# First activation chunk of the later FFN layers rounded on the Vector engine, and one more gate tile in the opening FFN step

A Trainium2 kernel in raw Bass, reviewed for correctness before it was run.

## The reference

~~~python
import jax, jax.numpy as jnp
from jax import lax
import numpy as np
D_MODEL = 1024
BATCH = 1
SEQ = 256
DEPTH = 2
GRID_W = 64
N_META = 16
HEAD_DIM = 64
N_Q_HEADS = D_MODEL // HEAD_DIM
N_KV_HEADS = 4
GROUP = N_Q_HEADS // N_KV_HEADS
QKV_WIDTH = (N_Q_HEADS + 2 * N_KV_HEADS) * HEAD_DIM
Q_BLOCK = 128
ROPE_AXIS = HEAD_DIM // 2
ROPE_THETA = 10000.0
D_RNN = D_MODEL
N_RG_BLOCKS = 4
RG_BW = D_RNN // N_RG_BLOCKS
CONV_W = 4
CONV_LEFT = 2
RG_C = 8.0
D_FF = 2816
N_ATTN = (DEPTH + 1) // 2
N_REC = DEPTH // 2
NORM_EPS = 1e-6
kernel_name = "hybrid_gqa_rglru_macaron_encoder"
def rms_norm(x, g):
    xf = x.astype(jnp.float32)
    y = xf * lax.rsqrt(jnp.mean(xf * xf, axis=-1, keepdims=True) + NORM_EPS)
    return (y * g.astype(jnp.float32)).astype(x.dtype)
def swiglu(x, w_in, w_out):
    h = x @ w_in
    return (jax.nn.silu(h[..., :D_FF]) * h[..., D_FF:]) @ w_out
def axial_rope_tables(n_tok):
    rows = n_tok // GRID_W
    row = jnp.repeat(jnp.arange(rows, dtype=jnp.float32), GRID_W)
    col = jnp.tile(jnp.arange(GRID_W, dtype=jnp.float32), rows)
    zeros = jnp.zeros((N_META,), jnp.float32)
    row = jnp.concatenate([zeros, row])
    col = jnp.concatenate([zeros, col])
    inv = 1.0 / (ROPE_THETA ** (jnp.arange(0, ROPE_AXIS, 2, dtype=jnp.float32) / ROPE_AXIS))
    theta = jnp.concatenate([row[:, None] * inv, col[:, None] * inv], axis=-1)
    return jnp.cos(theta), jnp.sin(theta)
def apply_rope(x, cos, sin):
    shape = (1, cos.shape[0]) + (1,) * (x.ndim - 3) + (ROPE_AXIS,)
    c = cos.reshape(shape).astype(x.dtype)
    s = sin.reshape(shape).astype(x.dtype)
    x1, x2 = x[..., :ROPE_AXIS], x[..., ROPE_AXIS:]
    return jnp.concatenate([x1 * c - x2 * s, x1 * s + x2 * c], axis=-1)
def attention_mixer(x, w_qkv, q_gain, k_gain, w_o, cos, sin):
    B, L, _ = x.shape
    qkv = x @ w_qkv
    q = qkv[..., :N_Q_HEADS * HEAD_DIM].reshape(B, L, N_KV_HEADS, GROUP, HEAD_DIM)
    k = qkv[..., N_Q_HEADS * HEAD_DIM:(N_Q_HEADS + N_KV_HEADS) * HEAD_DIM].reshape(B, L, N_KV_HEADS, HEAD_DIM)
    v = qkv[..., (N_Q_HEADS + N_KV_HEADS) * HEAD_DIM:].reshape(B, L, N_KV_HEADS, HEAD_DIM)
    q = apply_rope(rms_norm(q, q_gain), cos, sin) * (HEAD_DIM ** -0.5)
    k = apply_rope(rms_norm(k, k_gain), cos, sin)
    def attend(qb):
        s = jnp.einsum('bqhgd,bkhd->bhgqk', qb, k).astype(jnp.float32)
        p = jax.nn.softmax(s, axis=-1).astype(v.dtype)
        return jnp.einsum('bhgqk,bkhd->bqhgd', p, v)
    o_meta = attend(q[:, :N_META])
    n_real = L - N_META
    n_blk = n_real // Q_BLOCK
    qr = q[:, N_META:].reshape(B, n_blk, Q_BLOCK, N_KV_HEADS, GROUP, HEAD_DIM).swapaxes(0, 1)
    o_real = lax.map(attend, qr).swapaxes(0, 1).reshape(B, n_real, N_KV_HEADS, GROUP, HEAD_DIM)
    o = jnp.concatenate([o_meta, o_real], axis=1).reshape(B, L, N_Q_HEADS * HEAD_DIM)
    return o @ w_o
def _lin_combine(left, right):
    a1, b1 = left
    a2, b2 = right
    return a1 * a2, a2 * b1 + b2
def recurrent_mixer(x, w_in, conv_w, conv_b, gate_w, gate_b, lam, w_out):
    B, L, _ = x.shape
    u = x @ w_in
    gate = jax.nn.gelu(u[..., :D_RNN])
    xr = u[..., D_RNN:]
    xp = jnp.pad(xr, ((0, 0), (CONV_LEFT, CONV_W - 1 - CONV_LEFT), (0, 0)))
    xc = conv_b + sum(xp[:, j:j + L] * conv_w[j] for j in range(CONV_W))
    xb = xc.reshape(B, L, N_RG_BLOCKS, RG_BW)
    g = jnp.einsum('blhi,dghij->dgblhj', xb, gate_w).reshape(2, 2, B, L, D_RNN)
    g = jax.nn.sigmoid((g + gate_b[:, :, None, None, :]).astype(jnp.float32))
    r, i = g[:, 0], g[:, 1]
    log_a = -RG_C * r * jax.nn.softplus(-lam.astype(jnp.float32))[:, None, None, :]
    a = jnp.exp(log_a)
    b = jnp.sqrt(-jnp.expm1(2.0 * log_a)) * i * xc.astype(jnp.float32)[None]
    _, h_f = lax.associative_scan(_lin_combine, (a[0], b[0]), axis=1)
    _, h_b = lax.associative_scan(_lin_combine, (a[1], b[1]), axis=1, reverse=True)
    y = (h_f + h_b).astype(x.dtype) * gate
    return y @ w_out
def setup_inputs(seed: int = 0) -> dict:
    key = jax.random.key(seed)
    ks = jax.random.split(key, 20)
    nrm = lambda k, shape, fan_in: jax.random.normal(k, shape, jnp.float32) * (fan_in ** -0.5)
    a0 = jax.random.uniform(ks[14], (N_REC, 2, D_RNN), jnp.float32, 0.9, 0.999)
    return {
        "x": jax.random.normal(ks[0], (BATCH, SEQ, D_MODEL), jnp.float32),
        "meta_tokens": jax.random.normal(ks[1], (N_META, D_MODEL), jnp.float32),
        "norm_gains": 1.0 + 0.05 * jax.random.normal(ks[2], (DEPTH, 6, D_MODEL), jnp.float32),
        "ffn_w_in": nrm(ks[3], (DEPTH, 2, D_MODEL, 2 * D_FF), D_MODEL),
        "ffn_w_out": nrm(ks[4], (DEPTH, 2, D_FF, D_MODEL), D_FF),
        "attn_w_qkv": nrm(ks[5], (N_ATTN, D_MODEL, QKV_WIDTH), D_MODEL),
        "attn_q_gain": 1.0 + 0.05 * jax.random.normal(ks[6], (N_ATTN, HEAD_DIM), jnp.float32),
        "attn_k_gain": 1.0 + 0.05 * jax.random.normal(ks[7], (N_ATTN, HEAD_DIM), jnp.float32),
        "attn_w_o": nrm(ks[8], (N_ATTN, N_Q_HEADS * HEAD_DIM, D_MODEL), N_Q_HEADS * HEAD_DIM),
        "rec_w_in": nrm(ks[9], (N_REC, D_MODEL, 2 * D_RNN), D_MODEL),
        "rec_conv_w": nrm(ks[10], (N_REC, CONV_W, D_RNN), CONV_W),
        "rec_conv_b": 0.01 * jax.random.normal(ks[11], (N_REC, D_RNN), jnp.float32),
        "rec_gate_w": nrm(ks[12], (N_REC, 2, 2, N_RG_BLOCKS, RG_BW, RG_BW), RG_BW),
        "rec_gate_b": 0.01 * jax.random.normal(ks[13], (N_REC, 2, 2, D_RNN), jnp.float32),
        "rec_lambda": jnp.log(a0) - jnp.log1p(-a0),
        "rec_w_out": nrm(ks[15], (N_REC, D_RNN, D_MODEL), D_RNN),
    }
def reference(x, meta_tokens, norm_gains, ffn_w_in, ffn_w_out, attn_w_qkv, attn_q_gain,
              attn_k_gain, attn_w_o, rec_w_in, rec_conv_w, rec_conv_b, rec_gate_w,
              rec_gate_b, rec_lambda, rec_w_out):
    B, n_tok, _ = x.shape
    h = jnp.concatenate([jnp.broadcast_to(meta_tokens.astype(x.dtype)[None], (B, N_META, D_MODEL)), x], axis=1)
    cos, sin = axial_rope_tables(n_tok)
    for layer in range(DEPTH):
        g = norm_gains[layer]
        h = h + 0.5 * rms_norm(swiglu(rms_norm(h, g[0]), ffn_w_in[layer, 0], ffn_w_out[layer, 0]), g[1])
        hn = rms_norm(h, g[2])
        if layer % 2 == 0:
            j = layer // 2
            m = attention_mixer(hn, attn_w_qkv[j], attn_q_gain[j], attn_k_gain[j], attn_w_o[j], cos, sin)
        else:
            j = layer // 2
            m = recurrent_mixer(hn, rec_w_in[j], rec_conv_w[j], rec_conv_b[j], rec_gate_w[j],
                                rec_gate_b[j], rec_lambda[j], rec_w_out[j])
        h = h + rms_norm(m, g[3])
        h = h + 0.5 * rms_norm(swiglu(rms_norm(h, g[4]), ffn_w_in[layer, 1], ffn_w_out[layer, 1]), g[5])
    return h[:, N_META:]
_drawn_inputs = setup_inputs
def setup_inputs(seed=0):
    import zlib
    import numpy as np
    out = dict(_drawn_inputs(seed))
    spreads = {}
    factors = {'rec_conv_b': 4.296, 'rec_gate_b': 34.252}
    for name, (base, spread) in spreads.items():
        noise = np.random.default_rng([zlib.crc32(name.encode()), seed]).standard_normal(out[name].shape)
        drawn = base * np.exp(spread * noise) if base else spread * noise
        out[name] = __import__('jax').numpy.asarray(drawn.astype(out[name].dtype))
    for name, factor in factors.items():
        out[name] = (out[name] * factor).astype(out[name].dtype)
    return out
~~~

## The kernel before

This version passed the check below.

Parts that the change does not touch are left out, as marked.

~~~python
from contextlib import ExitStack
import numpy as np
import concourse.bass as bass
from concourse import mybir
ALU = mybir.AluOpType
ACT = mybir.ActivationFunctionType
F32 = mybir.dt.float32
F32R = mybir.dt.float32r
AX_X = mybir.AxisListType.X
P = 128
D = 1024
KC = D // P
SEQ = 256
META = 16
L = SEQ + META
FF = 2816
FC = FF // P
HD = 64
NKV = 4
GROUP = 4
QT_N = D // P
KT_N = NKV * HD // P
TURNED = 6
QKT = KT_N + QT_N
CONVW = 4
CONVL = 2
NB = 4
GRID_W = 64
THETA = 10000.0
EPS = 1e-6
EPS_SCALE = float(np.sqrt(D // P * EPS))
WEIGHT_SLOTS = 4
UNIT_TILES = 16
OUT_K = (6, 6, 5, 5)
TOK = [(0, P), (P, P), (2 * P, L - 2 * P)]
KT = 96
KTOK = [0, KT, L - KT]
OVERLAP = 2 * KT - KTOK[2]
FFN_IN_UNITS = FC
FFN_OUT_UNITS = 4 * len(OUT_K)
FFN_UNITS = FFN_IN_UNITS + FFN_OUT_UNITS
U_QKV = FFN_UNITS
U_WO = U_QKV + 6
U_FFN = [0, U_WO + 4, U_WO + 4 + FFN_UNITS, 0]
U_REC = U_FFN[2] + FFN_UNITS
REC_ORDER = ["x0", "x1", "x2", "g0", "x3", "g1", "e0", "e1", "g2", "e2", "g3", "e3"]
U_ROUT = U_REC + len(REC_ORDER)
U_FFN[3] = U_ROUT + 4
LAST_K = (4, 4, 4, 4, 4, 2)
U_LAST = U_FFN[3] + FFN_IN_UNITS
UNITS = U_LAST + 2 * len(LAST_K)
BLOCKS_HELD = 3
ROUT_PLAN = [(c, 0, 4) for c in range(KC)] + [(c, 4, 6) for c in range(6)] + [(c, 6, 8) for c in range(6)] + [(6, 4, 8), (7, 4, 8)]
GAIN = lambda layer, i, c: (layer * 6 + i) * KC + c
V_CONVW, V_CONVB, V_GATEB, V_LAM, V_QG, V_KG = 0, 32, 40, 72, 88, 89
VB = 90
C_ID, C_ONES, C_BONES, C_ROT, C_COS, C_SIN = 0, P, P + 1, P + 3, 2 * P + 3, 2 * P + 3 + L
C_N = 2 * P + 3 + 2 * L
NPROJ = 6
WARM = 13
STEPS_S = 9
STEPS = NKV // 2 * STEPS_S
COLUMNS = 17
def first_tile(step):
    p, q = divmod(step, STEPS_S)
    return COLUMNS * p + max(0, 2 * q - 1)
# ... lines 67 to 79 left out
TURN = turning()
def pair_of(step):
    p, q = divmod(step, STEPS_S)
    tile, half = divmod(q - 1, 2)
# ... lines 84 to 87 left out
def factor_column(a):
    p, i = divmod(a, COLUMNS)
    return COLUMNS * p + (i - 1) % COLUMNS
def last_factor(step):
    p, q = divmod(step, STEPS_S)
    return 3 * (KT_N + 4 * p + (3 if q == 0 else (q - 1) // 2)) + 3
# ... lines 94 to 116 left out
def build(nc, x, meta, gains, ffn_in, ffn_out, w_qkv, q_gain, k_gain, w_o, rec_in, conv_w, conv_b,
          gate_w, gate_b, lam, rec_out, consts, out):
    ctx = ExitStack()
    with ctx:
        def sb(name, shape, dt=F32):
            return ctx.enter_context(nc.sbuf_tensor(name, shape, dt))
        def sem(name):
            return ctx.enter_context(nc.semaphore(name))
        h = sb("h", [P, KC, L])
        with nc.sbuf_tensor("rout_x", [P, 2, KC * L], F32) as rout_x:
# ... lines 127 to 129 left out
        with nc.sbuf_tensor("rout_w", [P, 2, WEIGHT_SLOTS, UNIT_TILES * P], F32) as rout_w:
# ... lines 131 to 164 left out
        with nc.sbuf_tensor("ah", [P, FC, L], F32R) as ah, nc.sbuf_tensor("al", [P, FC, L], F32R) as al:
            pass
        with nc.sbuf_tensor("tok_in", [P, 3, D], F32) as tok_in, nc.sbuf_tensor("vrow", [96, 2, P], F32) as vrow:
            pass
        with nc.sbuf_tensor("qt", [P, QT_N, L], F32) as qt, nc.sbuf_tensor("kd", [P, NKV, L], F32) as kd, \
                nc.sbuf_tensor("vt", [KT, 3, NKV * HD], F32) as vt, nc.sbuf_tensor("pt", [KT, 2, 3, GROUP, L], F32) as pt:
            pass
        with nc.sbuf_tensor("xc", [P, NB, 2, L], F32) as xc, nc.sbuf_tensor("gr", [P, BLOCKS_HELD, 2, 2, L], F32) as gr, \
                nc.sbuf_tensor("gi", [P, BLOCKS_HELD, 2, 2, L], F32) as gi, nc.sbuf_tensor("gw", [P, BLOCKS_HELD, 2, 2, L], F32) as gw:
            pass
        ctx.enter_context(nc.sbuf_tensor("region", [P, 2 * FC * L], F32))
        with nc.psum_tensor("score_odd", [P, 2, 512], F32) as score_odd, nc.psum_tensor("flipped", [P, 3, 512], F32) as flipped, \
                nc.psum_tensor("weighed", [P, 512], F32) as weighed, nc.psum_tensor("score_even", [P, 2, 512], F32) as score_even:
            pass
        bank = [ctx.enter_context(nc.psum_tensor(f"bank{i}", [P, 512], F32)) for i in range(8)]
        SUM_POST, SUM_PRE = bank[6], bank[7]
        SC = 384
        QSUM, ROTB, QSCALE = bank[5], bank[3], bank[6]
        U_VAL = U_QKV + 5
# ... lines 184 to 187 left out
        SCORE = (score_even, score_odd)
# ... lines 189 to 196 left out
        ys = tmp
        qt_row, qs_row = (v.rearrange("p c l -> p (c l)") for v in (qt[:, :, :], qs))
        def row_start(t):
            return t % 2 * (L + META)
        def row_parts(t):
            a = row_start(t)
            if t % 2:
                return (a, slice(0, 2 * P)), (a - META, slice(2 * P, L))
            return ((a, slice(0, L)),)
        h_tok, y_tok = (v[:, :, :].rearrange("p c l -> p (c l)")[:, 0:2 * D].rearrange("p (t c) -> p t c", t=2) for v in (mg, tmp))
        last_gain = prow[:, :, :].rearrange("p c l -> p (c l)")[:, 0:D]
        junk = pad[:, :, :].rearrange("p c l -> p (c l)")[:, 0:D // 2]
        s_in, s_vec = sem("gains_landed"), sem("vectors_landed")
        table_loaded, warm_set = sem("table_loaded"), sem("warm_set")
        s_rope = sem("rotary_tables_landed")
        s_xin = [sem("left_tokens_landed"), sem("right_tokens_landed")]
        first_landed = sem("first_half_landed")
        landed = [sem(f"landed{i}") for i in range(WEIGHT_SLOTS)]
        wh_ready, w_ready, out_unit_used = sem("wh_ready"), sem("w_ready"), sem("out_unit_used")
        vecs_t, x_trans = sem("vecs_transposed"), sem("x_transposed")
        lam_a, lam_v = sem("lambda_act"), sem("lambda_dve")
        h_ready, xh_ready, x_ready = sem("h_ready"), sem("xh_ready"), sem("x_ready")
        hsq_ready, hacc_step, pre_sum, pre_root, rc_ready, r_spread, r_ready = (sem(n) for n in (
            "hsq_ready", "hacc_step", "pre_sum", "pre_root", "rc_ready", "r_spread", "r_ready"))
        gu_done, gate_scaled, silu_done, up_scaled, a_full, ah_ready, a_ready = (sem(n) for n in (
# ... lines 222 to 230 left out
        rout_landed = [sem(f"rout_landed{i}") for i in range(4)]
        g_done, sig_done, exp_done, tanh_done, rec_step, root_done, ix_done, b_done, scan_done, ysum_done = (sem(n) for n in (
            "g_done", "sig_done", "exp_done", "tanh_done", "rec_step", "root_done", "ix_done", "b_done", "scan_done", "ysum_done"))
        e_done, e_scaled, gelu_done, y_full = (sem(n) for n in ("e_done", "e_scaled", "gelu_done", "y_full"))
        s_out, s_gain = sem("out_stored"), sem("last_gain_landed")
        h_turned, h_turned_copied = sem("h_turned"), sem("h_turned_copied")
        last_unit_used, y_done, y_squared, y_sum, y_root, y_gained = (sem(n) for n in (
            "last_unit_used", "y_done", "y_squared", "y_sum", "y_root", "y_gained"))
        y_factor, out_ready = sem("y_factor"), [sem("out_ready0"), sem("out_ready1")]
        vec_ready = sem("vec_ready")
        norm_q_sum, norm_q_root, norm_q_ready, shift_ready, rest_doubled = (sem(n) for n in (
            "norm_q_sum", "norm_q_root", "norm_q_ready", "shift_ready", "rest_doubled"))
        s_vin, wh_half, w_half = (sem(n) for n in ("norm_gains_landed", "wh_half", "w_half"))
        landed_at, count = [], [0] * WEIGHT_SLOTS
        for u in range(UNITS):
            if U_ROUT <= u < U_FFN[3]:
                landed_at.append(None)
                continue
            gates = U_REC <= u < U_ROUT and REC_ORDER[u - U_REC][0] == "g"
            count[u % WEIGHT_SLOTS] += 64 if gates else 16
            landed_at.append(count[u % WEIGHT_SLOTS])
        def slot(u):
            return u % WEIGHT_SLOTS
        E0_SLOT = slot(U_REC + REC_ORDER.index("e0"))
        ROUT_W = (rout_w[:, 0, E0_SLOT, :], rout_w[:, 1, E0_SLOT, :], rout_x[:, 0, 0:UNIT_TILES * P], rout_x[:, 1, 0:UNIT_TILES * P])
        ROUT_BANKS = (0, 1, 4, 5)
# ... lines 257 to 259 left out
        FFN_OF_PROJ = {0: 0, 2: 1, 3: 2, 5: 3}
        X_OF_FFN = (0, 2, 3, 5)
        PRE_GAIN = [(0, 0), (0, 2), (0, 4), (1, 0), (1, 2), (1, 4)]
        POST_GAIN = [(0, 1), (0, 3), (0, 5), (1, 1), (1, 3), (1, 5)]
        PROJ_BANKS = {n: ((4, 5), (0, 1), (0, 1), (2, 3)) if n in FFN_OF_PROJ else ((6, 7), (2, 3), (4, 5), (0, 1)) if n == 1 else ((0, 1), (2, 3), (4, 5), (0, 1))
# ... lines 265 to 267 left out
        ACC = 9
        def last_bank(half, t):
            return bank[(4, 2)[half] + t]
        def ffn_banks(m, n=0):
            if (m, n) == (3, 3):
                return (6, 1)
            return {0: (0, 1), 1: (2, 3), 2: (4, 5)}.get(m, (2, 3) if m % 2 == 0 else (0, 1))
        REC_BANKS = {"x0": bank[0:2], "x1": bank[2:4], "x2": bank[4:6], "x3": bank[2:4],
                     "e0": bank[4:6], "e1": bank[2:4], "e2": bank[4:6], "e3": bank[2:4]}
        GATE_BANKS = (bank[6], bank[7], bank[0], bank[1])
        block = ctx.enter_context(nc.Block())
        @block.sync
        def _(sp):
# ... lines 281 to 285 left out
            def ffn(n):
# ... lines 287 to 292 left out
                if n == 0:
                    for part, done in enumerate((first_landed, landed[0])):
                        sp.dma_start(raw[:, 0, 1024 * part:1024 * part + 1024].rearrange("p (k c) -> p k c", k=KC // 2),
                                     vin[:, 4 * part:4 * part + 4, 0:256]).then_inc(done, 16)
                    load(1, 0, KC, vin[:, :, FF:FF + 256])
                    pair(2, 0, 256)
# ... lines 299 to 379 left out
            next_input(2, 256)
            sp.wait_ge(w_ready, U_REC + REC_ORDER.index("e3") + 1)
            next_input(3, FF + 256)
            sp.wait_ge(e_done, KC)
# ... lines 384 to 393 left out
        def _(pe):
            def product(dst, u, tile, mh, ml, first, last):
                a = wh[:, slot(u), tile * P:(tile + 1) * P]
                b = wl[:, slot(u), tile * P:(tile + 1) * P]
# ... lines 398 to 400 left out
            def keep_warm(products, dst):
                for _ in range(products):
                    pe.matmul(dst[:, 0:P], ident, ident, start=True, stop=True)
            def chunk(tiles, k, norm, t0, done=None):
                pe.wait_ge(xh_ready, KC * norm + k + 1)
                if done is not None and k == KC - 1:
                    pe.wait_ge(x_ready, KC * norm + KC)
                    for dst, u, tile in tiles:
                        product(dst, u, tile, xh[:, k, t0:L], xl[:, k, t0:L], False, True).then_inc(done, 1)
                    return
                for dst, u, tile in tiles:
# ... lines 412 to 415 left out
                return [pe.matmul(dst, wh[:, slot(u), tile * P:(tile + 1) * P], xl[:, k, t0:L], start=False, stop=k == KC - 1)
                        for dst, u, tile in tiles]
            def first_tiles(tiles):
                for k in range(KC):
                    if k % 4 == 0:
                        pe.wait_ge(w_ready if k else w_half, 1)
                    pe.wait_ge(xh_ready, k + 1)
                    for dst, u, m in tiles:
                        a, b = (v[:, slot(u), (2 * k + m) * P:(2 * k + m + 1) * P] for v in (wh, wl))
# ... lines 425 to 441 left out
                last.then_inc(pre_sum, 1)
            def spread_r(n):
                pe.wait_ge(rc_ready, n + 1)
                if n == 5:
                    for t in range(2):
                        pe.matmul(SUM_PRE[:, SC + 3 + t:SC + 4 + t], root[:, META + t * P:META + (t + 1) * P], ident[:, 0:1], start=True, stop=True)
                spread(SUM_PRE, rc_pre).then_inc(r_spread, 1)
            def ffn(n):
                u0, f0, x0, t0, pj = U_FFN[n], n * FC, X_OF_FFN[n] * KC, FFN_T0[n], X_OF_FFN[n]
                tiles = [[(bank[ffn_banks(m)[part]][:, t0:L], u0 + part, m) for m in range(2)] for part in range(2)]
                if n == 0:
                    first_tiles(tiles[0])
                for step in ([tiles[0] + tiles[1]] if n else tiles[1:]):
                    for k in range(KC):
                        if k == 0 and n == 0:
                            pe.wait_ge(w_half, 2)
                        elif k == (0 if n else 4):
                            pe.wait_ge(w_ready, step[-1][1] + 1)
                        last = chunk([(dst, u, 2 * k + m) for dst, u, m in step], k, X_OF_FFN[n], t0)
                for m in range(2):
                    last[-2 + m].then_inc(gu_done, 1)
                if n == 0:
                    pe.wait_ge(s_vec, 16 * 6)
                    pe.transpose(bank[6][:, 0:VB], vrow[0:VB, 1, :], ident[0:VB, 0:VB]).then_inc(vecs_t, 1)
                def mtile(u, it, m, banks, f, before):
                    if before is not None:
                        pe.wait_ge(up_scaled, before + 1 + WEIGHT_SLOTS * it)
                    for part in range(2):
                        if m == 0:
                            pe.wait_ge(w_ready, u + 1 + part + WEIGHT_SLOTS * it)
                        for k in range(KC):
                            last = product(bank[banks[part]][:, t0:L], u + part, 2 * k + m,
                                           xh[:, k, t0:L], xl[:, k, t0:L], k == 0, k == KC - 1)
                            if f == f0 + 2 and (part, k) == ((0, 2) if n else (0, 7)):
                                mean_of_h(X_OF_FFN[n])
                            if f == f0 + 2 and (part, k) == ((0, 6) if n else (1, 2)):
                                spread_r(X_OF_FFN[n])
                    last.then_inc(gu_done, 1)
                def pair(p, it):
                    for j in range(2):
                        m = 2 * p + j
                        before = {2: None, 3: f0, 4: f0 + 1}.get(m, f0 + m - 2)
                        mtile(u0 + 2 * p, it, j, ffn_banks(m), f0 + m, before)
                def gates_ahead():
                    for part in range(2):
                        pe.wait_ge(w_ready, u0 + 3 + part)
                        for m in (2, 3):
                            if part and m == 3:
                                pe.wait_ge(up_scaled, f0 + 1)
                            for k in range(KC):
                                last = product(bank[ffn_banks(m, n)[part]][:, t0:L], u0 + 2 + part, 2 * k + m - 2,
                                               xh[:, k, t0:L], xl[:, k, t0:L], k == 0, k == KC - 1)
                                if (part, m, k) == (0, 3, 3):
                                    mean_of_h(X_OF_FFN[n])
                                if (part, m, k) == (1, 2, 0):
                                    spread_r(X_OF_FFN[n])
                            if part:
                                last.then_inc(gu_done, 1)
                if n == 3:
                    gates_ahead()
                else:
                    pair(1, 0)
                pair(2, 0)
                if n == 3:
                    turn_h(0)
                pair(3, 0)
                if n == 3:
# ... lines 509 to 520 left out
                def group(g, it, banks, check):
                    k0 = 0
                    for j, kn in enumerate(OUT_K):
                        pe.wait_ge(w_ready, v0 + 4 * g + j + 1 + WEIGHT_SLOTS * it)
                        for m in range(2):
                            if check and j == 0:
                                pe.wait_ge(mg_ready, 8 * pj + 2 * g + m - 1 + 2 * it)
                            for k in range(kn):
                                if g == 0 and m == 0:
                                    pe.wait_ge(a_ready, f0 + k0 + k + 1)
                                last = product(bank[banks[m]][:, t0:L], v0 + 4 * g + j, 2 * k + m,
                                               ah[:, k0 + k, t0:L], al[:, k0 + k, t0:L],
# ... lines 533 to 543 left out
            def mean_of_projection(pj):
# ... lines 545 to 549 left out
                keep_warm(9, bank[3] if pj == 4 else bank[5])
            def projection(pj, u0, ready, step, part):
                t0 = PROJ_T0[pj]
                ahead = 3 if pj == 1 else 0
# ... lines 554 to 558 left out
                for g in range(4):
# ... lines 560 to 563 left out
                    for k, m in order:
                        if g == 3 and k == 0:
                            pe.wait_ge(mg_ready, 8 * pj + m + 1)
                        if g == 0 and m == 0:
                            pe.wait_ge(ready, k // step + 1)
                        last = product(bank[PROJ_BANKS[pj][g][m]][:, t0:L], u0 + g, 2 * k + m,
                                       part(True, k)[:, t0:L], part(False, k)[:, t0:L], k == 0, k == KC - 1)
# ... lines 571 to 815 left out
            def recurrent_out():
                for c, k0, k1 in ROUT_PLAN:
# ... lines 818 to 824 left out
                    if k1 == KC and c >= 4:
                        pe.wait_ge(mg_ready, 8 * 4 + c - 3)
                    for k in range(k0, k1):
                        pe.wait_ge(y_full, k // 2 + 1)
# ... lines 829 to 837 left out
            for c in range(KC):
# ... lines 839 to 842 left out
                if c >= 4:
                    pe.wait_ge(h_ready, c - 3)
                for t, (a, n) in enumerate(TOK):
                    last = pe.transpose(bank[4 + c % 4][:, a:a + n], tok_in[0:n, t, c * P:(c + 1) * P], ident[0:n, 0:n])
# ... lines 847 to 860 left out
        def _(act):
            def high(u, it, kn=KC, freed=None, units=1):
                act.wait_ge(landed[slot(u)], landed_at[u] + 16 * it)
                if freed is not None:
                    act.wait_ge(*freed)
                act.activation(wh[:, slot(u), 0:kn * 256], raw[:, slot(u), 0:kn * 256], ACT.Copy).then_inc(wh_ready, units)
            def x_high(n, c):
                t0 = PROJ_T0[n - 1] if n else 0
                g = GAIN(*PRE_GAIN[n], c)
                act.wait_ge(h_ready, 8 * n + c + 1)
                act.activation(xh[:, c, t0:L], h[:, c, t0:L], ACT.Copy, scale=vec_a[:, g:g + 1]).then_inc(xh_ready, 1)
            def h_square(n, c):
                t0 = PROJ_T0[n - 1] if n else 0
                act.activation(tmp[:, c, t0:L], h[:, c, t0:L], ACT.Square).then_inc(hsq_ready, 1)
            def make_x(n):
                for c in range(KC):
                    x_high(n, c)
                    h_square(n, c)
            def root_of_h(n):
                act.wait_ge(pre_sum, n + 1)
                act.activation(rc_pre[:, :], SUM_PRE[0:KT, SC:SC + 3], ACT.Sqrt, bias=0.0 if n else EPS).then_inc(pre_root, 1)
            def square_tile(pj, m, b, it=0):
                t0 = PROJ_T0[pj]
                gains_of = vec_h if pj in FFN_OF_PROJ else vec_a
                g = GAIN(*POST_GAIN[pj], 0) + m
                act.wait_ge(proj_done, 8 * pj + m + 1 + 2 * it)
                act.wait_ge(acc_step, ACC * pj + m + 1 + 2 * it)
                act.activation(sqb[:, m % 2, t0:L], bank[b][:, t0:L], ACT.Square).then_inc(sq_ready, 1)
                if isinstance(it, int):
                    act.activation(mg[:, m, t0:L], bank[b][:, t0:L], ACT.Copy, scale=gains_of[:, g:g + 1]).then_inc(mg_ready, 1)
                else:
                    act.activation(mg[:, bass.ds(2 * it + m, 1), t0:L].rearrange("p a l -> p (a l)"), bank[b][:, t0:L],
                                   ACT.Copy, scale=gains_of[:, bass.ds(2 * it + g, 1)]).then_inc(mg_ready, 1)
            def root_of_projection(pj):
                a = PROJ_T0[pj]
# ... lines 896 to 900 left out
                act.wait_ge(pre_sum, pj + 1)
                act.activation(hacc[:, a:L], root[:, a:L], ACT.Square, scale=EPS_SCALE).then_inc(hacc_set, 1)
            loads = [0]
            def load_table(func):
# ... lines 905 to 908 left out
            def lambda_exponents():
                act.wait_ge(vec_ready, 3)
                act.activation(small[:, 0, :], vec_b[:, V_LAM:V_QG], ACT.Abs).then_inc(lam_a, 1)
                act.wait_ge(lam_a, 1)
                act.activation(small[:, 1, :], small[:, 0, :], ACT.Exp, scale=-1.0).then_inc(lam_a, 1)
            def ffn(n, after):
                u0, f0, t0, pj = U_FFN[n], n * FC, FFN_T0[n], X_OF_FFN[n]
                def silu(m, it=0):
                    b = m % 2
                    act.wait_ge(gate_scaled, f0 + m + 1 + 4 * it)
                    if f0 + m >= 2:
                        act.wait_ge(a_full, f0 + m - 1 + 4 * it)
                    act.activation(sl[:, b, t0:L], gp[:, b, t0:L], ACT.Silu).then_inc(silu_done, 1)
                def hidden_high(m, it=0):
                    b = m % 2
                    act.wait_ge(a_full, f0 + m + 1 + 4 * it)
                    act.activation(ah[:, m, t0:L] if isinstance(it, int) else
                                   ah[:, bass.ds(4 * it + m, 1), t0:L].rearrange("p a l -> p (a l)"),
                                   aa[:, b, t0:L], ACT.Copy).then_inc(ah_ready, 1)
                def pair(p, it=0):
                    for m in (2 * p, 2 * p + 1):
# ... lines 930 to 971 left out
                        next_unit(g, 3, it, None)
                def next_unit(g, j, it, freed):
                    if g < 3:
                        high(u0 + FFN_IN_UNITS + 4 * g + j + 4, it, OUT_K[j], freed)
                    elif after:
                        high(u0 + FFN_UNITS + j, 0, KC, freed)
                if n == 0:
                    lambda_exponents()
                load_table(ACT.Sqrt)
                group(0)
                with act.Fori(0, 2) as it:
                    group(1, it)
                group(3)
                root_of_projection(pj)
            def copy_h(i):
                t, half = divmod(i, 2)
                act.wait_ge(h_turned, i + 1)
                act.wait_ge(root_inverted, 5)
                act.activation(h_tok[:, t, 512 * half:512 * half + 512], bank[6][:, :], ACT.Copy, scale=root_tok[:, t:t + 1]).then_inc(h_turned_copied, 1)
            def last_out():
                load_table(ACT.Sqrt)
                for i in range(5):
                    high(U_LAST + 4 + i, 0, KC, (last_unit_used, i + 1))
                def squares(half, t):
                    act.wait_ge(y_done, 2 * half + t + 1)
# ... lines 997 to 1003 left out
                high(U_LAST + 11, 0, 2 * LAST_K[-1], (last_unit_used, 7))
                for t in range(2):
                    squares(1, t)
                    act.wait_ge(y_sum, t + 1)
                    act.wait_ge(y_squared, 3 + t)
                    act.activation(yrt[:, t, 1:2], ysq[:, t, 1:2], ACT.Sqrt, scale=4.0 / D, bias=yrt[:, t, 0:1]).then_inc(y_root, 1)
            def projection(pj, u0):
                for g in range(4):
                    square_tile(pj, 2 * g, PROJ_BANKS[pj][g][0])
                    square_tile(pj, 2 * g + 1, PROJ_BANKS[pj][g][1])
                    if g < 3:
                        high(u0 + g + 4, 0)
                root_of_projection(pj)
            def attention():
                def squared(t):
                    act.wait_ge(qk_done, t + 1)
                    act.wait_ge(hacc_step, 8 * 1 + 1)
                    if t >= 2:
                        act.wait_ge(q_sum, t - 1 if t % 2 or t == 2 else t)
                    for a, cols in row_parts(t) if t >= KT_N else ((t % 2 * L, slice(0, L)),):
                        last = act.activation(qs_row[:, a:a + cols.stop - cols.start], qk_bank(t)[:, cols], ACT.Square)
                    last.then_inc(q_squared, 1)
                    if 2 <= t < TURNED + 2:
                        act.wait_ge(q_rot, t - 1)
                    if t >= 2:
                        act.wait_ge(q_cos, t - 1)
                    g = 1 if t < KT_N else 0
                    act.activation(qp[:, t % 2, :], qk_bank(t)[:, 0:L], ACT.Copy, scale=qg[:, g:g + 1]).then_inc(q_gained, 1)
                def partners(t):
                    act.wait_ge(q_gained, t + 1)
# ... lines 1034 to 1111 left out
            def recurrent():
# ... lines 1113 to 1123 left out
                def tangents(n):
# ... lines 1125 to 1127 left out
                    for d in range(2):
                        for i in range(2):
                            act.activation(gw[:, n % BLOCKS_HELD, d, i, :], gr[:, n % BLOCKS_HELD, d, i, :], ACT.Tanh,
                                           scale=c4[:, d, 2 * n + i:2 * n + i + 1]).then_inc(tanh_done, 1)
                def exponents(n):
                    act.wait_ge(tanh_done, 4 * n + 4)
                    for d in range(2):
                        for i in range(2):
                            v = gr[:, n % BLOCKS_HELD, d, i, :]
                            act.activation(v, v, ACT.Exp, scale=c8[:, d, 2 * n + i:2 * n + i + 1]).then_inc(exp_done, 1)
                def input_scale(n):
                    for d in range(2):
                        act.wait_ge(rec_step, 4 * n + 2 * d + 2)
                        v = gw[:, n % BLOCKS_HELD, d]
                        act.activation(v, v, ACT.Sqrt, scale=-1.0).then_inc(root_done, 1)
                def gelu(n):
                    act.wait_ge(e_scaled, 2 * n + 2)
# ... lines 1145 to 1177 left out
                gelu(3)
                load_table(ACT.Sqrt)
                high(U_FFN[3], 0, KC, (xr_done, 8), 5)
                high(U_FFN[3] + 1, 0, KC, (e_done, 6))
            def recurrent_out():
                t0 = PROJ_T0[4]
                for m in range(KC):
                    g = GAIN(*POST_GAIN[4], m)
                    act.wait_ge(proj_done, 8 * 4 + m + 1)
                    act.wait_ge(acc_step, ACC * 4 + m + 1)
                    act.activation(sqb[:, m % 2, t0:L], rout_dst(m), ACT.Square).then_inc(sq_ready, 1)
                    act.activation(mg[:, m, t0:L], rout_dst(m), ACT.Copy, scale=vec_a[:, g:g + 1]).then_inc(mg_ready, 1)
                    if m == 5:
                        high(U_FFN[3] + 2, 0, KC, (proj_done, 8 * 4 + 4))
                root_of_projection(4)
            act.dma_start(tok_in[0:META, 0, :], meta).then_inc(s_xin[0], 16)
            act.dma_start(cst[:, 0:C_ROT], consts[:, 0:C_ROT]).then_inc(s_in, 16)
            act.dma_start(vrow[:, 0, :], gains.rearrange("l i (c p) -> (l i c) p", p=P)).then_inc(s_vin, 16)
            act.wait_ge(warm_set, 1)
            load_table(ACT.Sqrt)
            act.wait_ge(vec_ready, 1)
            def high_half(u, i):
                if (u, i) == (0, 0):
                    act.wait_ge(first_landed, 16)
                else:
                    act.wait_ge(landed[slot(u)], landed_at[u])
                cols = slice(i * KC * P, (i + 1) * KC * P)
                act.activation(wh[:, slot(u), cols], raw[:, slot(u), cols], ACT.Copy).then_inc(wh_ready if i else wh_half, 1)
            for c in range(3):
                x_high(0, c)
# ... lines 1208 to 1211 left out
            for c in range(5, KC):
                act.wait_ge(x_trans, c + 1)
                act.wait_ge(h_ready, c)
                act.activation(h[:, c, :], bank[4 + c % 4][:, 0:L], ACT.Copy).then_inc(h_ready, 1)
                x_high(0, c)
            high_half(1, 0)
# ... lines 1218 to 1240 left out
        def _(dve):
            def low(u, it, kn=KC, units=1):
                dve.wait_ge(wh_ready, u + 1 + WEIGHT_SLOTS * it)
                w = raw[:, slot(u), 0:kn * 256]
                dve.tensor_tensor(wl[:, slot(u), 0:kn * 256], w, wh[:, slot(u), 0:kn * 256].bitcast(F32), ALU.subtract).then_inc(w_ready, units)
            def low_x(n, c):
                t0 = PROJ_T0[n - 1] if n else 0
                g = GAIN(*PRE_GAIN[n], c)
                dve.wait_ge(xh_ready, 8 * n + c + 1)
                dve.scalar_tensor_tensor(xl[:, c, t0:L], h[:, c, t0:L], vec_a[:, g:g + 1], xh[:, c, t0:L].bitcast(F32),
                                         ALU.mult, ALU.subtract).then_inc(x_ready, 1)
# ... lines 1252 to 1258 left out
            def add_squares(pj, m, it=0):
                t0 = PROJ_T0[pj]
                dve.wait_ge(sq_ready, 8 * pj + m + 1 + 2 * it)
                dve.wait_ge(acc_step, ACC * pj + m + 2 + 2 * it)
                dve.tensor_tensor(acc[:, t0:L], acc[:, t0:L], sqb[:, m % 2, t0:L], ALU.add).then_inc(acc_step, 1)
            def clear_sum():
                dve.memset(acc[:, :], 0.0).then_inc(acc_step, 2)
            def invert_root(n):
                dve.wait_ge(hacc_set, n)
                dve.reciprocal(root[:, PROJ_T0[n]:L], root[:, PROJ_T0[n]:L]).then_inc(root_inverted, 1)
            def residual(pj):
                n, t0 = pj + 1, PROJ_T0[pj]
                if pj:
                    dve.wait_ge(h_restored, 8 * pj)
                dve.wait_ge(mg_ready, 8 * pj + 8)
                dve.wait_ge(post_root, pj + 1)
                def scale(c):
                    dve.tensor_tensor(h[:, c, t0:L], h[:, c, t0:L], root[:, t0:L], ALU.mult).then_inc(h_scaled, 1)
                def add(c):
                    dve.wait_ge(h_scaled, 8 * pj + c + 1)
                    dve.tensor_tensor(h[:, c, t0:L], h[:, c, t0:L], mg[:, c, t0:L], ALU.add).then_inc(h_ready, 1)
                for c in range(KC):
                    scale(c)
                    add(c)
                    if c >= 1:
                        low_x(n, c - 1)
                low_x(n, KC - 1)
                if n == 5:
                    low(U_FFN[3] + 2, 0)
                sum_squares(n)
            def sum_squares(n):
                t0 = PROJ_T0[n - 1] if n else 0
                dve.wait_ge(hsq_ready, 8 * n + KC)
                dve.tensor_tensor(tmp[:, 4:8, t0:L], tmp[:, 4:8, t0:L], tmp[:, 0:4, t0:L], ALU.add).then_inc(hacc_step, 1)
                dve.wait_ge(hacc_step, 8 * n + 1)
                dve.tensor_tensor(tmp[:, 4:6, t0:L], tmp[:, 4:6, t0:L], tmp[:, 6:8, t0:L], ALU.add).then_inc(hacc_step, 1)
                dve.wait_ge(hacc_step, 8 * n + 2)
                if n == 0:
                    dve.tensor_tensor(hacc[:, :], tmp[:, 4, :], tmp[:, 5, :], ALU.add).then_inc(hacc_step, KC - 2)
                    return
                dve.wait_ge(hacc_set, n)
                dve.tensor_tensor(tmp[:, 4, t0:L], tmp[:, 4, t0:L], tmp[:, 5, t0:L], ALU.add).then_inc(hacc_step, 1)
                dve.wait_ge(hacc_step, 8 * n + 3)
                dve.tensor_tensor(hacc[:, t0:L], hacc[:, t0:L], tmp[:, 4, t0:L], ALU.add).then_inc(hacc_step, KC - 3)
            def ffn(n, after):
                u0, f0, t0, pj = U_FFN[n], n * FC, FFN_T0[n], X_OF_FFN[n]
# ... lines 1305 to 1314 left out
                def scaled(m, it=0):
                    banks = ffn_banks(m, n)
                    b = m % 2
                    dve.wait_ge(gu_done, f0 + m + 1 + 4 * it)
                    if f0 + m >= 2:
                        dve.wait_ge(silu_done, f0 + m - 1 + 4 * it)
                    dve.tensor_tensor(gp[:, b, t0:L], bank[banks[0]][:, t0:L], r[:, t0:L], ALU.mult).then_inc(gate_scaled, 1)
                    dve.tensor_tensor(up[:, b, t0:L], bank[banks[1]][:, t0:L], r[:, t0:L], ALU.mult).then_inc(up_scaled, 1)
                def hidden(m, it=0):
                    b = m % 2
                    dve.wait_ge(silu_done, f0 + m + 1 + 4 * it)
                    dve.wait_ge(up_scaled, f0 + m + 1 + 4 * it)
                    if f0 + m >= 2:
                        dve.wait_ge(ah_ready, f0 + m - 1 + 4 * it)
                    dve.tensor_tensor(aa[:, b, t0:L], sl[:, b, t0:L], up[:, b, t0:L], ALU.mult).then_inc(a_full, 1)
                def tile_low(m, it=0):
                    b = m % 2
                    dve.wait_ge(ah_ready, f0 + m + 1 + 4 * it)
                    if isinstance(it, int):
                        d, s = al[:, m, t0:L], ah[:, m, t0:L].bitcast(F32)
# ... lines 1335 to 1758 left out
_INS = ["x", "meta_tokens", "norm_gains", "ffn_w_in", "ffn_w_out", "attn_w_qkv", "attn_q_gain", "attn_k_gain",
        "attn_w_o", "rec_w_in", "rec_conv_w", "rec_conv_b", "rec_gate_w", "rec_gate_b", "rec_lambda", "rec_w_out"]
_LAYERED = _INS[5:]
_OUT = (1, SEQ, D)
def kernel(**inputs):
# ... lines 1764 to 1767 left out
    for name in _INS:
        a = np.ascontiguousarray(inputs[name])
        arrays[f"in_{name}"] = a
        ap = nc.dram_tensor(f"in_{name}", a.shape, mybir.dt.from_np(a.dtype), kind="ExternalInput").ap()
        args.append(ap[0] if name == "x" or name in _LAYERED else ap)
    arrays["in_consts"] = shape_constants()
    args.append(nc.dram_tensor("in_consts", (P, C_N), F32, kind="ExternalInput").ap())
    out = nc.dram_tensor("out_0", _OUT, F32, kind="ExternalOutput").ap()
# ... lines 1776 to 1779 left out
~~~

## The change

At the start of FFN 1, 2 and 3, the change shortens the path from the residual update to the first matmul. ACT precomputes `mgx`, the first projected chunk times the next pre-norm gain. DVE then forms `xh[:, 0]` as `h*g + mgx` straight after scaling `h`, without the trip through ACT. To fill the PE while later chunks arrive, the gate product of hidden tile 2 joins the opening step as a fifth tile, and the later tile code skips that part and issues the mean and spread products at new places.

~~~diff
--- before.py
+++ after.py
@@ -49,8 +49,9 @@
 LAST_K = (4, 4, 4, 4, 4, 2)
 U_LAST = U_FFN[3] + FFN_IN_UNITS
 UNITS = U_LAST + 2 * len(LAST_K)
 BLOCKS_HELD = 3
+FIRST_BY_DVE = (1, 2, 4)
 ROUT_PLAN = [(c, 0, 4) for c in range(KC)] + [(c, 4, 6) for c in range(6)] + [(c, 6, 8) for c in range(6)] + [(6, 4, 8), (7, 4, 8)]
 GAIN = lambda layer, i, c: (layer * 6 + i) * KC + c
 V_CONVW, V_CONVB, V_GATEB, V_LAM, V_QG, V_KG = 0, 32, 40, 72, 88, 89
 VB = 90
@@ -205,8 +206,9 @@
             return ((a, slice(0, L)),)
         h_tok, y_tok = (v[:, :, :].rearrange("p c l -> p (c l)")[:, 0:2 * D].rearrange("p (t c) -> p t c", t=2) for v in (mg, tmp))
         last_gain = prow[:, :, :].rearrange("p c l -> p (c l)")[:, 0:D]
         junk = pad[:, :, :].rearrange("p c l -> p (c l)")[:, 0:D // 2]
+        mgx = pad[:, 0, 0:L]
         s_in, s_vec = sem("gains_landed"), sem("vectors_landed")
         table_loaded, warm_set = sem("table_loaded"), sem("warm_set")
         s_rope = sem("rotary_tables_landed")
         s_xin = [sem("left_tokens_landed"), sem("right_tokens_landed")]
@@ -239,8 +241,9 @@
         y_factor, out_ready = sem("y_factor"), [sem("out_ready0"), sem("out_ready1")]
         vec_ready = sem("vec_ready")
         norm_q_sum, norm_q_root, norm_q_ready, shift_ready, rest_doubled = (sem(n) for n in (
             "norm_q_sum", "norm_q_root", "norm_q_ready", "shift_ready", "rest_doubled"))
+        mgx_ready = sem("first_chunk_gained")
         s_vin, wh_half, w_half = (sem(n) for n in ("norm_gains_landed", "wh_half", "w_half"))
         landed_at, count = [], [0] * WEIGHT_SLOTS
         for u in range(UNITS):
             if U_ROUT <= u < U_FFN[3]:
@@ -450,32 +453,33 @@
                 u0, f0, x0, t0, pj = U_FFN[n], n * FC, X_OF_FFN[n] * KC, FFN_T0[n], X_OF_FFN[n]
                 tiles = [[(bank[ffn_banks(m)[part]][:, t0:L], u0 + part, m) for m in range(2)] for part in range(2)]
                 if n == 0:
                     first_tiles(tiles[0])
-                for step in ([tiles[0] + tiles[1]] if n else tiles[1:]):
+                gate = [(bank[ffn_banks(2, n)[0]][:, t0:L], u0 + 2, 0)]
+                for step in ([tiles[0] + tiles[1] + gate] if n else tiles[1:]):
                     for k in range(KC):
                         if k == 0 and n == 0:
                             pe.wait_ge(w_half, 2)
                         elif k == (0 if n else 4):
                             pe.wait_ge(w_ready, step[-1][1] + 1)
                         last = chunk([(dst, u, 2 * k + m) for dst, u, m in step], k, X_OF_FFN[n], t0)
                 for m in range(2):
-                    last[-2 + m].then_inc(gu_done, 1)
+                    last[(2 if n else 0) + m].then_inc(gu_done, 1)
                 if n == 0:
                     pe.wait_ge(s_vec, 16 * 6)
                     pe.transpose(bank[6][:, 0:VB], vrow[0:VB, 1, :], ident[0:VB, 0:VB]).then_inc(vecs_t, 1)
                 def mtile(u, it, m, banks, f, before):
                     if before is not None:
                         pe.wait_ge(up_scaled, before + 1 + WEIGHT_SLOTS * it)
-                    for part in range(2):
+                    for part in range(1 if n and f == f0 + 2 else 0, 2):
                         if m == 0:
                             pe.wait_ge(w_ready, u + 1 + part + WEIGHT_SLOTS * it)
                         for k in range(KC):
                             last = product(bank[banks[part]][:, t0:L], u + part, 2 * k + m,
                                            xh[:, k, t0:L], xl[:, k, t0:L], k == 0, k == KC - 1)
-                            if f == f0 + 2 and (part, k) == ((0, 2) if n else (0, 7)):
+                            if f == f0 + 2 and (part, k) == ((1, 0) if n else (0, 7)):
                                 mean_of_h(X_OF_FFN[n])
-                            if f == f0 + 2 and (part, k) == ((0, 6) if n else (1, 2)):
+                            if f == f0 + 2 and (part, k) == ((1, 4) if n else (1, 2)):
                                 spread_r(X_OF_FFN[n])
                     last.then_inc(gu_done, 1)
                 def pair(p, it):
                     for j in range(2):
@@ -484,17 +488,17 @@
                         mtile(u0 + 2 * p, it, j, ffn_banks(m), f0 + m, before)
                 def gates_ahead():
                     for part in range(2):
                         pe.wait_ge(w_ready, u0 + 3 + part)
-                        for m in (2, 3):
+                        for m in (2, 3) if part else (3,):
                             if part and m == 3:
                                 pe.wait_ge(up_scaled, f0 + 1)
                             for k in range(KC):
                                 last = product(bank[ffn_banks(m, n)[part]][:, t0:L], u0 + 2 + part, 2 * k + m - 2,
                                                xh[:, k, t0:L], xl[:, k, t0:L], k == 0, k == KC - 1)
-                                if (part, m, k) == (0, 3, 3):
+                                if (part, m, k) == (0, 3, 0):
                                     mean_of_h(X_OF_FFN[n])
-                                if (part, m, k) == (1, 2, 0):
+                                if (part, m, k) == (0, 3, 4):
                                     spread_r(X_OF_FFN[n])
                             if part:
                                 last.then_inc(gu_done, 1)
                 if n == 3:
@@ -873,10 +877,17 @@
                 t0 = PROJ_T0[n - 1] if n else 0
                 act.activation(tmp[:, c, t0:L], h[:, c, t0:L], ACT.Square).then_inc(hsq_ready, 1)
             def make_x(n):
                 for c in range(KC):
-                    x_high(n, c)
+                    if c or n - 1 not in FIRST_BY_DVE:
+                        x_high(n, c)
+                    else:
+                        act.wait_ge(h_ready, 8 * n + 1)
                     h_square(n, c)
+            def first_chunk_gained(pj):
+                g = GAIN(*PRE_GAIN[pj + 1], 0)
+                act.wait_ge(mg_ready, 8 * pj + 1)
+                act.activation(mgx[:, PROJ_T0[pj]:L], mg[:, 0, PROJ_T0[pj]:L], ACT.Copy, scale=vec_a[:, g:g + 1]).then_inc(mgx_ready, 1)
             def root_of_h(n):
                 act.wait_ge(pre_sum, n + 1)
                 act.activation(rc_pre[:, :], SUM_PRE[0:KT, SC:SC + 3], ACT.Sqrt, bias=0.0 if n else EPS).then_inc(pre_root, 1)
             def square_tile(pj, m, b, it=0):
@@ -980,8 +991,10 @@
                 load_table(ACT.Sqrt)
                 group(0)
                 with act.Fori(0, 2) as it:
                     group(1, it)
+                if pj in FIRST_BY_DVE:
+                    first_chunk_gained(pj)
                 group(3)
                 root_of_projection(pj)
             def copy_h(i):
                 t, half = divmod(i, 2)
@@ -1012,8 +1025,10 @@
                     square_tile(pj, 2 * g, PROJ_BANKS[pj][g][0])
                     square_tile(pj, 2 * g + 1, PROJ_BANKS[pj][g][1])
                     if g < 3:
                         high(u0 + g + 4, 0)
+                    if g == 1 and pj in FIRST_BY_DVE:
+                        first_chunk_gained(pj)
                 root_of_projection(pj)
             def attention():
                 def squared(t):
                     act.wait_ge(qk_done, t + 1)
@@ -1186,8 +1201,10 @@
                     act.wait_ge(proj_done, 8 * 4 + m + 1)
                     act.wait_ge(acc_step, ACC * 4 + m + 1)
                     act.activation(sqb[:, m % 2, t0:L], rout_dst(m), ACT.Square).then_inc(sq_ready, 1)
                     act.activation(mg[:, m, t0:L], rout_dst(m), ACT.Copy, scale=vec_a[:, g:g + 1]).then_inc(mg_ready, 1)
+                    if m == 1:
+                        first_chunk_gained(4)
                     if m == 5:
                         high(U_FFN[3] + 2, 0, KC, (proj_done, 8 * 4 + 4))
                 root_of_projection(4)
             act.dma_start(tok_in[0:META, 0, :], meta).then_inc(s_xin[0], 16)
@@ -1276,12 +1293,24 @@
                     dve.tensor_tensor(h[:, c, t0:L], h[:, c, t0:L], root[:, t0:L], ALU.mult).then_inc(h_scaled, 1)
                 def add(c):
                     dve.wait_ge(h_scaled, 8 * pj + c + 1)
                     dve.tensor_tensor(h[:, c, t0:L], h[:, c, t0:L], mg[:, c, t0:L], ALU.add).then_inc(h_ready, 1)
-                for c in range(KC):
+                def rounded(c):
+                    g = GAIN(*PRE_GAIN[n], c)
+                    dve.wait_ge(h_scaled, 8 * pj + c + 1)
+                    dve.wait_ge(mgx_ready, FIRST_BY_DVE.index(pj) + 1)
+                    dve.scalar_tensor_tensor(xh[:, c, t0:L], h[:, c, t0:L], vec_a[:, g:g + 1], mgx[:, t0:L],
+                                             ALU.mult, ALU.add).then_inc(xh_ready, 1)
+                first = 1 if pj in FIRST_BY_DVE else 0
+                if first:
+                    scale(0)
+                    rounded(0)
+                    add(0)
+                    low_x(n, 0)
+                for c in range(first, KC):
                     scale(c)
                     add(c)
-                    if c >= 1:
+                    if c > first:
                         low_x(n, c - 1)
                 low_x(n, KC - 1)
                 if n == 5:
                     low(U_FFN[3] + 2, 0)
~~~

## The check

The check is the build for the chip, then a run in the instruction-level simulator with its race detector on. The run must end, and the outputs must be finite and agree with the reference within bounds. The ways it can end:

A. it passes
B. a data race: two accesses to the same memory (SBUF, PSUM or DRAM) that nothing orders, a PSUM bank conflict among them
C. a semaphore race: a wait that different increments can meet, or an increment or clear that is not ordered with a wait and can change what the wait sees
D. deadlock or hang: instructions wait on each other for ever, whether the build finds the cycle, the simulator stops, or the run times out
E. NaN or inf turns up in an output or on the way
F. wrong values: finite, but they differ from the reference by more than the check allows
G. a read of memory that was never written or still holds another tile's data, or an access out of bounds
H. the build refuses the kernel: no space, an operand or instruction that the hardware rules do not allow, or a check of the builder such as low-precision accumulation
I. the chip stops the program with an error

## The review, before the run

**Riskiest: chunk 0 of `residual` on DVE.** The new order is `scale(0)`, `rounded(0)`, `add(0)`, `low_x(n, 0)`.

- `rounded(0)` reads `h[:, 0]` after `dve.wait_ge(h_scaled, 8 * pj + c + 1)`, which is good. `mgx` is covered by `mgx_ready`. It increments `xh_ready`.
- `add(0)` rewrites `h[:, 0]` in place and increments `h_ready`. It waits only for `h_scaled`, so it relies on DVE order against the read in `rounded(0)`. That write-after-read is the lesser doubt.
- `low_x(n, 0)` reads `h[:, 0]` as just written by `add(0)`. Its only wait is `dve.wait_ge(xh_ready, 8 * n + c + 1)`.

In the old code that wait was enough. The increment came from ACT's `x_high(n, c)`, which itself waits for `h_ready >= 8*n + c + 1`, so `add(c)` had finished.

Now take pj = 1, n = 2. `low_x` waits for `xh_ready >= 17`, and `rounded(0)` supplies the 17th increment before `add(0)` is issued. Nothing on DVE waits for `h_ready >= 17`. The write and the read of `h[:, 0, t0:L]` are adjacent DVE instructions with no completion wait between them.

The Trainium skill (VectorE: DVE Perf Modes) says the drain between DVE instructions does not make such a read safe. The kernel guards every comparable pair: `add` waits for `h_scaled`, `sum_squares` for `hacc_step`, `hidden` for `up_scaled`. The same hole recurs for pj = 2 and pj = 4. A stale read would put `-g*mg` error into `xl`, but the race detector should report it first.

**`xh_ready` with two producers.** ACT's `x_high(n, 1)` waits for `h_ready >= 8n+2`, from `add(1)`. That follows `low_x(n, 0)`, which has waited for the DVE increment. The order is fixed, with eight increments per norm as before.

**`mgx_ready`.** The three increments, for pj 1, 2 and 4, match `FIRST_BY_DVE.index(pj) + 1`. `first_chunk_gained` waits for `mg_ready >= 8*pj + 1`, so ACT's own read-after-write is guarded. The next overwrite of `mgx` comes well after DVE's read: `make_x` waits for `h_ready >= 8n+1`, which follows `rounded(0)`.

**`mgx` aliases `pad[:, 0, 0:L]`.** For pj = 4 the write follows `proj_done`, hence all of `y_full` and the convolution. For pj = 1 and 2 it precedes the recurrent layer. If the convolution's zero borders were set once at startup, they would be lost. The code setting them is not shown, so this is a second doubt (F).

**Opening step.** `gate` uses bank 4 and unit `u0 + 2`. Chunk 0 waits for `xh_ready`, produced after `residual` waited for `mg_ready >= 8*pj + 8`, so ACT has finished reading bank 4. `step[-1][1] + 1` becomes `u0 + 3`, which covers all three units. For FFN 3 this waits for `low(U_FFN[3] + 2, 0)` at the end of `residual`. The increments of PE that it depends on, such as `proj_done`, come before FFN 3 in PE's order, so it is slower but no cycle.

**Indices.** With five results, `last[2 + m]` is the up product of tile m. With n = 0 the list has two entries and `last[m]` equals the old `last[-2 + m]`. `gu_done` counts are unchanged.

**Skipped part.** `mtile` starts at part 1 only for n >= 1 and f == f0+2. `gates_ahead` drops (part 0, m 2). `mean_of_h` and `spread_r` still run once each, in order: (1,0) then (1,4), or (0,3,0) then (0,3,4).

**Numerics and types.** `g*h + g*mg` may round differently from `g*(h+mg)`, but `xl` is meant to take the remainder. DVE already writes the low halves, so the output form is not new.

Least trust: `low_x(n, 0)` directly after `add(0)`.

A 7%, B 83%, C 3%, D 2%, E 0.5%, F 3%, G 0.5%, H 0.8%, I 0.2%.
Forecast: B.

## The result

The version failed with a data race.

~~~text
RaceCondition: Single-core race (core 0)
READ(h) without proper synchronization with prior op WRITE(h) which is DVE instruction #387, but this READ is only synchronized with DVE instructions through #386.
Prior Instruction I-9717 : DVE TensorTensor wait:S[h_scaled]>=9 out=[dt.float32@h_set:[[2176, 128], [1, 272]]] in=[dt.float32@h_set:[[2176, 128], [1, 272]], dt.float32@mg_set:[[2176, 128], [1, 272]]] op=AluOpType.add  update:S[h_ready]++1
Current Instruction I-9719 : DVE TensorScalarPtr wait:S[xh_ready]>=17 out=[dt.float32r@xl_set:[[2176, 128], [1, 272]]] in=[dt.float32@h_set:[[2176, 128], [1, 272]], dt.float32@vec_a_set+32:[[96, 128], [1, 1]], dt.float32@xh_set:[[2176, 128], [1, 272]]] op0=AluOpType.mult reverse0=False op1=AluOpType.subtract reverse1=False apply_transpose=False is_tensor_scalar_addr=False is_scalar_tensor_tensor=True is_tensor_tensor_scan=False negate_second_output=False  update:S[x_ready]++1
~~~

## The repair

A later version passed the same check. Against the failing version:

~~~diff
--- before.py
+++ after.py
@@ -1299,18 +1299,19 @@
                     dve.wait_ge(h_scaled, 8 * pj + c + 1)
                     dve.wait_ge(mgx_ready, FIRST_BY_DVE.index(pj) + 1)
                     dve.scalar_tensor_tensor(xh[:, c, t0:L], h[:, c, t0:L], vec_a[:, g:g + 1], mgx[:, t0:L],
                                              ALU.mult, ALU.add).then_inc(xh_ready, 1)
                 first = 1 if pj in FIRST_BY_DVE else 0
                 if first:
                     scale(0)
                     rounded(0)
                     add(0)
+                    dve.wait_ge(h_ready, 8 * n + 1)
                     low_x(n, 0)
                 for c in range(first, KC):
                     scale(c)
                     add(c)
                     if c > first:
                         low_x(n, c - 1)
                 low_x(n, KC - 1)
                 if n == 5:
                     low(U_FFN[3] + 2, 0)
~~~

## Why

**Where it breaks.** For pj 1, 2 and 4, the changed `residual` runs chunk 0 as `scale(0)`, `rounded(0)`, `add(0)`, `low_x(n, 0)`. `add(0)` writes `h[:, 0, t0:L]` in place, and `low_x(n, 0)` then reads that range. Its only wait is `dve.wait_ge(xh_ready, 8 * n + c + 1)`.

**What that wait meant before.** The increment of `xh_ready` for chunk 0 came from `x_high(n, c)` on ACT. `x_high` first executes `act.wait_ge(h_ready, 8 * n + c + 1)`, and `add(c)` supplies that count. So the chain was `add(0)`, `h_ready`, ACT, `xh_ready`, `low_x(n, 0)`. The wait on `xh_ready` also proved that `add(0)` had finished, although `low_x` never names `h_ready`.

**What it means after.** For pj in `FIRST_BY_DVE`, `rounded(0)` on DVE makes that increment, and it is issued before `add(0)`. The chain no longer passes through `add(0)`.

**The numbers in the message.**
- The prior instruction waits for `S[h_scaled]>=9`. With `8 * pj + c + 1` this gives pj = 1, c = 0, so it is `add(0)` of `residual(1)`.
- The current instruction waits for `S[xh_ready]>=17`. With `8 * n + c + 1` this gives n = 2, c = 0, so it is `low_x(2, 0)` in the same call.
- In code order `rounded(0)` is the DVE operation just before `add(0)`. If `add(0)` is DVE instruction #387, `rounded(0)` is #386. Reaching 17 on `xh_ready` proves completion through #386 and no further, which is what the tool says.

By the code, the same hole lies in the calls with pj = 2 and pj = 4. The failing run stopped at pj = 1 and did not show them.

**Why chunks 1 to 7 are safe.** `x_high` on ACT still produces `xh_ready` there, after its wait on `h_ready`.

**The repair.** It is one line, `dve.wait_ge(h_ready, 8 * n + 1)`, placed between `add(0)` and `low_x(n, 0)`. `add(c)` in `residual(pj)` makes increment 8 * (pj + 1) + c + 1 of `h_ready`, and n = pj + 1. The awaited count is therefore the one that `add(0)` makes: 17 for pj = 1. The wait ties the read to the completion of the write, so it is a real cure and not a silenced check. It stands under `if first:` and so covers all three values of pj. The later version passed.

**What had nothing to do with it.** The repair leaves alone the fifth tile in the opening FFN step, the `last[(2 if n else 0) + m]` indexing, the moved `mean_of_h` and `spread_r`, `mgx` over `pad`, and the `mgx_ready` counts. The passing run contains all of them.

**What is not settled.** `add(0)` overwrites `h[:, 0]` after `rounded(0)` has read it, with no wait on `rounded(0)`. The check accepts this in the repaired version. Nothing shown says what the values would have been if the failing version had run on.

## On a chip

It could do harm on a chip: the Trainium skill, on the VectorE page "VectorE: DVE Perf Modes", reports that on trn2, with no semaphore between two consecutive DVE operations, a `tensor_copy` of the tail of a tile that the first just wrote reads its last columns stale, and no operation stands between `add(0)` and `low_x(n, 0)`. By the code, a stale `h` (scaled, without `mg`) would make `xl` about `-g*mg`, so that `xh + xl` loses the `mg` term in the columns read stale with no error raised. The page measured other instruction pairs, and its tile read covered the tail, whereas `low_x(n, 0)` starts at the first column that `add(0)` wrote. This kernel was not run on a chip, so whether the read would be stale there is open.

## The review in hindsight

The review was right and named the pair, the call and the count that the tool printed: `low_x(n, 0)` after `add(0)`, pj = 1, n = 2, `xh_ready >= 17`.

The deciding step was to ask who now makes the increment that `low_x` waits for, and what that producer had itself waited for. ACT's `x_high` had carried the wait on `h_ready`, while `rounded(0)` comes before `add(0)` and carries nothing about it. The review then looked for any other DVE wait on `h_ready >= 17` and found none. The repair adds precisely that wait.

Its two lesser doubts, the overwrite of `h[:, 0]` after the read in `rounded(0)` and the placing of `mgx` in `pad`, remain in the version that passed. It ranked both below the true fault. "The kernel guards every comparable pair" claims more than its three examples show, but the forecast did not need it.

## What to carry to other kernels

When the producer of a semaphore increment moves to another engine or to an earlier place, list everything that the old increment had proved, what its producer had waited for included, and check that each consumer still gets those guarantees by a wait or an explicit drain. A consumer may have relied on a second dependency that only travelled along with the first. Program order on DVE does not replace a completion wait for a read after a write: the race detector rejects it, and the skill page reports stale reads of that kind on trn2.
